# A change to a kernel

A Trainium2 kernel in raw Bass. Each change is traced through the code before it is run; then its result is given, and at the end why.

## The inputs

From the reference program:

~~~python
D_MODEL = 1024
BATCH = 1
SEQ = 512
DEPTH = 2
GRID_W = 64
CTX_LEN = 256
N_MIXERS = 2
N_ATTN_LAYERS = (DEPTH + N_MIXERS - 1) // N_MIXERS
N_GLA_LAYERS = DEPTH // N_MIXERS
RMS_EPS = 1e-6
ATTN_HEAD_DIM = 64
ATTN_HEADS = D_MODEL // ATTN_HEAD_DIM
ATTN_KV_HEADS = 4
ATTN_GROUP = ATTN_HEADS // ATTN_KV_HEADS
WINDOW = 128
ATTN_BLOCK = 128
ATTN_HALO = -(-WINDOW // ATTN_BLOCK) * ATTN_BLOCK
ROPE_THETA = 10000.0
ROPE_AXIS_DIM = ATTN_HEAD_DIM // 2
GLA_HEADS = 4
GLA_KEY_DIM = D_MODEL // 2 // GLA_HEADS
GLA_VAL_DIM = D_MODEL // GLA_HEADS
GLA_GATE_RANK = 16
GLA_GATE_NORM = 16.0
GLA_CHUNK = 64
N_EXPERTS = 16
N_GROUPS = 4
EXPERTS_PER_GROUP = N_EXPERTS // N_GROUPS
TOP_K = 2
D_EXPERT = D_MODEL // 2
MOE_BLOCK = 256
kernel_name = 'hybrid_swa_gla_grouped_moe_dit'
F32 = jnp.float32
_drawn_inputs = setup_inputs
def setup_inputs(seed: int = 0) -> dict:
    key = jax.random.key(seed)
    ks = jax.random.split(key, 23)
    def nrm(k, shape, scale):
        return jax.random.normal(k, shape, F32) * scale
    D = D_MODEL
    qkv_w = ATTN_HEADS * ATTN_HEAD_DIM + 2 * ATTN_KV_HEADS * ATTN_HEAD_DIM
    kd = GLA_HEADS * GLA_KEY_DIM
    vd = GLA_HEADS * GLA_VAL_DIM
    return {
        'x': nrm(ks[0], (BATCH, SEQ, D), 1.0),
        'c': nrm(ks[1], (BATCH, D), 1.0),
        'ctx': nrm(ks[2], (BATCH, CTX_LEN, D), 1.0),
        'c_ctx': nrm(ks[3], (D,), 1.0),
        'ada_w': nrm(ks[4], (DEPTH, D, 6 * D), 0.5 * D ** -0.5),
        'ada_b': nrm(ks[5], (DEPTH, 6 * D), 0.02),
        'norm_mix_g': 1.0 + nrm(ks[6], (DEPTH, D), 0.05),
        'norm_ffn_g': 1.0 + nrm(ks[7], (DEPTH, D), 0.05),
        'final_g': 1.0 + nrm(ks[8], (D,), 0.05),
        'attn_w_qkv': nrm(ks[9], (N_ATTN_LAYERS, D, qkv_w), D ** -0.5),
        'attn_w_o': nrm(ks[10], (N_ATTN_LAYERS, ATTN_HEADS * ATTN_HEAD_DIM, D), (ATTN_HEADS * ATTN_HEAD_DIM) ** -0.5),
        'attn_sinks': nrm(ks[11], (N_ATTN_LAYERS, ATTN_HEADS), 0.5),
        'gla_w_in': nrm(ks[12], (N_GLA_LAYERS, D, 2 * kd + 2 * vd), D ** -0.5),
        'gla_w_a1': nrm(ks[13], (N_GLA_LAYERS, 2, D, GLA_GATE_RANK), D ** -0.5),
        'gla_w_a2': nrm(ks[14], (N_GLA_LAYERS, 2, GLA_GATE_RANK, kd), GLA_GATE_RANK ** -0.5),
        'gla_b_a': nrm(ks[15], (N_GLA_LAYERS, 2, kd), 0.1),
        'gla_norm_g': 1.0 + nrm(ks[16], (N_GLA_LAYERS, GLA_VAL_DIM), 0.05),
        'gla_w_o': nrm(ks[17], (N_GLA_LAYERS, vd, D), vd ** -0.5),
        'router_w': nrm(ks[18], (D, N_EXPERTS), D ** -0.5),
        'router_b': nrm(ks[19], (N_EXPERTS,), 0.01),
        'moe_w_gate': nrm(ks[20], (DEPTH, N_EXPERTS, D, D_EXPERT), D ** -0.5),
        'moe_w_up': nrm(ks[21], (DEPTH, N_EXPERTS, D, D_EXPERT), D ** -0.5),
        'moe_w_down': nrm(ks[22], (DEPTH, N_EXPERTS, D_EXPERT, D), D_EXPERT ** -0.5),
    }
def setup_inputs(seed=0):
    import zlib
    import numpy as np
    out = dict(_drawn_inputs(seed))
    spreads = {}
    factors = {'attn_sinks': 8.0, 'gla_b_a': 3.99, 'gla_norm_g': 3.096}
    for name, (base, spread) in spreads.items():
        noise = np.random.default_rng([zlib.crc32(name.encode()), seed]).standard_normal(out[name].shape)
        drawn = base * np.exp(spread * noise) if base else spread * noise
        out[name] = __import__('jax').numpy.asarray(drawn.astype(out[name].dtype))
    for name, factor in factors.items():
        out[name] = (out[name] * factor).astype(out[name].dtype)
    return out
~~~

## The kernel

This version passes the check below. Parts that the changes do not touch are left out, as marked.

~~~python
from contextlib import ExitStack
import numpy as np
import concourse.bass as bass
from concourse import mybir
from concourse.alu_op_type import AluOpType as ALU
ACT = mybir.ActivationFunctionType
F32 = mybir.dt.float32
I32 = mybir.dt.int32
U32 = mybir.dt.uint32
AX = mybir.AxisListType.X
P = 128
D = 1024
KC = D // P
SEQ, CTX = 512, 256
NL, NX = SEQ // P, CTX // P
NT = NL + NX
GRID_W = 64
EPS = 1e-6
NEG = -1e30
PW = 512
RING = 3
HEADS, HD = 16, 64
HQ = 4
GH, GK, GV = 4, 128, 256
RANK = 16
SUB = 32
NE, NG, EPG = 16, 4, 4
# ... lines 28 to 59 left out
        self.arena, self.at, self.end = arena, at, end
# ... lines 61 to 72 left out
        self.eng, self.sem, self.n, self.base = eng, sem, 0, None
# ... lines 74 to 77 left out
def build(nc, a, out):
    with ExitStack() as ctx:
        sem = lambda name: ctx.enter_context(nc.semaphore(name))
        const_np, coff = constants()
        ncon = const_np.shape[1]
        ARENA = 53100
        arena = ctx.enter_context(nc.sbuf_tensor("arena", [P, ARENA], F32))
        slot_idx = ctx.enter_context(nc.sbuf_tensor("slot_idx", [P, NT * 2], U32))
        table_i = ctx.enter_context(nc.sbuf_tensor("table_i", [P, 32], I32))
        ps = [ctx.enter_context(nc.psum_tensor(f"bank{b}", [P, 512], F32)) for b in range(8)]
        mods = nc.dram_tensor("mods", [2, 2 * 6 * D], F32, kind="Internal").ap()
# ... lines 89 to 92 left out
        X = fixed.take(NT, D)
        rows0 = fixed.at
        rows = fixed.take(6, D)
        hT0 = fixed.at
        hT = fixed.take(KC, NT * P)
# ... lines 98 to 101 left out
        stat = fixed.take(256)
        R0 = fixed.at
        C = lambda k: con[:, coff[k][0]:coff[k][1]]
        ident, ones = C("ident"), C("ones")
        region = lambda at=R0, end=ARENA: Region(arena, at, end)
        ss, ms, rstd = stat[:, 0:32], stat[:, 32:64], stat[:, 64:96]
        r = region()
        hbuf = r.take(2, D)
        junk = r.take(D)
# ... lines 111 to 115 left out
        prob, probT = r.take(2, 640), r.take(2, 640)
# ... lines 117 to 120 left out
        o_tok = region(hT0, R0).take(NT, D)
        oT = qT
        wo_tmp = r.take(512)
        r = region()
        H = r.take(NT, D)
        xg = r.take(D)
        xT = r.take(KC, P)
        sil, hid, hidT, ysb = r.take(DE), r.take(DE), r.take(FC, P), r.take(D)
        comb = r.take(4, D)
        rw = r.take(KC, NE)
        rt = Region(arena, r.at, r.at + 96 * 10 + 200)
        sc, sel, posn, s1, s2, M, t96, t96b, slot = [rt.take(NT, NE) for _ in range(9)]
        gs, gpos, g1, gt = [rt.take(NT, NG) for _ in range(4)]
        c1, c2, slotf = rt.take(NT), rt.take(NT), rt.take(NT, 2)
        r.at = rt.at
# ... lines 136 to 142 stand in the diff
        zq = region(hb_at).take(2, 512)
        a2b = region(hb_at + 1024).take(2, 512)
        ktok, kTg, qTg, Vg, G = r.take(NT, 512), r.take(GH, SEQ), r.take(GH, SEQ), r.take(NT, D), r.take(NL, D)
        xc_at = RING * KC * PW + NL * D
# ... lines 147 to 153 left out
        r3 = region(hb_at, hb_at + 2048)
        qh1, qp = r3.take(SEQ), r3.take(SEQ)
        khat = r3.take(NT, P)
        S_tmp = r3.take(GV)
# ... lines 158 to 165 stand in the diff
        rsg = stat[:, 120:128]
        def ring_panel(slot):
            return ring[:, slot].rearrange("p (k n) -> p k n", k=KC)
        def panel(j):
            return ring_panel(j % RING)
# ... lines 171 to 184 left out
        J_WO0 = ADA + 3
        J_M0 = J_WO0 + 2
        J_GLA = J_M0 + 3
        J_WO1 = J_GLA + 6
        J_M1 = J_WO1 + 2
        consts_loaded, c_loaded, c_silu = sem("consts_loaded"), sem("c_loaded"), sem("c_silu")
        x_in, zeroed, zero_ready = sem("x_in"), sem("zeroed"), sem("zero_ready")
# ... lines 192 to 198 stand in the diff
        qkv_product, z_ready, qkv_turned, qkvT_copied = sem("qkv_product"), sem("z_ready"), sem("qkv_turned"), sem("qkvT_copied")
        scores_done, shift_ready, probs_ready = sem("scores_done"), sem("shift_ready"), sem("probs_ready")
        pa_turned, pb_turned, pa_copied, pb_copied = sem("pa_turned"), sem("pb_turned"), sem("pa_copied"), sem("pb_copied")
        pv_done, sinkarg_ready, sinkexp_ready, o_ready = sem("pv_done"), sem("sinkarg_ready"), sem("sinkexp_ready"), sem("o_ready")
        wo_product, wo_added = [sem("wo_product0"), sem("wo_product1")], [sem("wo_added0"), sem("wo_added1")]
        logits_done, gates_exp, picks_ready, ranks_done = sem("logits_done"), sem("gates_exp"), sem("picks_ready"), sem("ranks_done")
        table_ready, scattered = sem("table_ready"), sem("scattered")
# ... lines 206 to 208 left out
        gathered = [sem("gathered_a"), sem("gathered_b")]
        combined = sem("combined")
        a_product, a_copied, z_product, ln_ready, la_ready = sem("a_product"), sem("a_copied"), sem("z_product"), sem("ln_ready"), sem("la_ready")
        gla_product, gla_evac, gla_turned, glaT_copied, silu_g = sem("gla_product"), sem("gla_evac"), sem("gla_turned"), sem("glaT_copied"), sem("silu_g")
        b_done, b_copied, tails_done, tails_exp = sem("b_done"), sem("b_copied"), sem("tails_done"), sem("tails_exp")
        args_ready, exps_ready, kq_ready, khat_ready = sem("args_ready"), sem("exps_ready"), sem("kq_ready"), sem("khat_ready")
        s_done, s_masked, p_done, state_ready, og_done = sem("s_done"), sem("s_masked"), sem("p_done"), sem("state_ready"), sem("og_done")
        og_sq, og_rstd, og_ready = sem("og_sq"), sem("og_rstd"), sem("og_ready")
        out_stored, ones_row = sem("out_stored"), sem("ones_row")
        SMALL = {"sinks": 16, "router": (48, 144), "gla": 96, "grow1": 112}
        NORM = {"mix0": (list(range(NT)), 0), "ffn0": (list(range(NT)), 6), "mix1": (list(range(NT)), 12),
                "ffn1": (list(range(NL)), 18), "final": (list(range(NL)), 22)}
        TURN = {"mix0": 0, "wo0": 6, "ffn0": 12, "mix1": 18, "wo1": 24, "ffn1": 28}
        MODULE = {"mix0": (0, 0, "norm_mix_g"), "ffn0": (0, 3, "norm_ffn_g"), "mix1": (1, 0, "norm_mix_g"), "ffn1": (1, 3, "norm_ffn_g")}
        ROWSEQ = ["mix0", "ffn0", "mix1", "ffn1", "final"]
        gla_steps = ([(0, t) for t in range(NL)] + [(1, t) for t in range(NT)] + [(n, t) for n in (2, 3) for t in range(NT)]
                     + [(n, t) for n in (4, 5) for t in range(NL)])
        gla_last = [max(m for m, (n, _) in enumerate(gla_steps) if n == k) + 1 for k in range(6)]
        turn_of = {m: i for i, m in enumerate([m for m, (n, t) in enumerate(gla_steps) if n < 2 and t < NL])}
        phases = {}
        def barrier(eng):
            phases[eng.engine] = phases.get(eng.engine, 0) + 1
            eng.drain().then_inc(phase_end, 1)
            eng.wait_ge(phase_end, 4 * phases[eng.engine])
        def wait_panel(eng, j, extra=None):
# ... lines 234 to 237 left out
        def _(sp):
# ... lines 239 to 261 left out
            def experts(l, j0, first_waits, extra):
                s = L[l]
                wg = a["moe_w_gate"][l].rearrange("e (k p) n -> e p k n", p=P)
                wu = a["moe_w_up"][l].rearrange("e (k p) n -> e p k n", p=P)
                wd = a["moe_w_down"][l].rearrange("e (f p) n -> e p f n", p=P)
                for n, w in enumerate((wg, wu, wd)):
                    first_waits[n]()
                    load(j0 + n, w[0], FC if n == 2 else KC)
                sp.wait_ge(table_ready, l + 1)
                nblk = sp.value_load(table_i[0:1, 31:32], min_val=NE, max_val=NE + MAX_EXTRA)
                sp.wait_ge(scattered, 16 * 2 * (NT if l == 0 else NT + NL))
                sp.dma_start(xg, xbuf[0:P, :]).then_inc(s["x_loaded"], 16)
                with sp.Fori(1, nblk) as i:
                    e = sp.value_load(table_i[0:1, bass.ds(i, 1)], min_val=0, max_val=NE - 1)
                    sp.wait_ge(s["x_turned"], i)
                    sp.dma_start(xg, xbuf[bass.ds(i * P, P), :]).then_inc(s["x_loaded"], 16)
                    for n, (w, used) in enumerate(((wg, "gate_done"), (wu, "up_done"), (wd, "down_done"))):
                        sp.wait_ge(s[used], i)
                        src = w[bass.ds(e, 1)].rearrange("o p k n -> (o p) k n")
                        load(j0 + n, src, FC if n == 2 else KC)
# ... lines 282 to 288 stand in the diff
                    sp.wait_ge(L[0][("gate_done", "up_done", "down_done")[n]], n0)
                else:
                    sp.wait_ge(gla_product, gla_last[n - 3])
                load(J_GLA + n, cols(a["gla_w_in"][0], n))
# ... lines 293 to 299 stand in the diff
                sp.dma_start(out[t * P:(t + 1) * P, :], H[:, t]).then_inc(out_stored, 16)
            sp.wait_ge(out_stored, 16 * NL)
        @block.gpsimd
        def _(pool):
# ... lines 304 to 318 left out
                    pool.wait_ge(mods_stored[k], 16 * (js[-1] + 1) // 2)
# ... lines 320 to 356 stand in the diff
                step(nc.gpsimd.tensor_tensor(stat[:, 130:131], C("one"), C("one"), ALU.mult))
                for t in range(T):
                    m = t + (0 if l == 0 else NT)
                    if t >= 2:
                        pool.wait_ge(combined, m - 1)
                    for c in range(2):
                        pool.indirect_dma_start(
# ... lines 364 to 386 stand in the diff
            small(gnrow, a["gla_norm_g"].to_broadcast([P, GV]))
# ... lines 388 to 391 left out
            for n in range(GH * NL):
                pool.wait_ge(og_sq, n + 1)
                step(nc.gpsimd.tensor_scalar(msg[:, n % 8:n % 8 + 1], ssg[:, n % 8:n % 8 + 1], 1.0 / GV, EPS, ALU.mult, ALU.add))
# ... lines 395 to 439 stand in the diff
                        nc.tensor.matmul(ps[5][:, t * NE:(t + 1) * NE], ones, M[:, t2], start=(t2 == 0), stop=False)
                    nc.tensor.matmul(ps[5][:, t * NE:(t + 1) * NE], C("before"), M[:, t], start=(t == 0), stop=True)
                mm = product(ps[6][:, 0:NE], lambda t: ones, lambda t: M[:, t], T)
                mm.then_inc(ranks_done, 1)
                barrier(pe)
                nblk = pe.value_load(table_i[0:1, 31:32], min_val=NE, max_val=NE + MAX_EXTRA)
                gp, up, dp = panel(j0), panel(j0 + 1), down_panel(j0 + 2)
                def turn_block():
                    for k in range(KC):
                        mm = nc.tensor.transpose(ps[k // 4][:, (k % 4) * P:(k % 4 + 1) * P], xg[:, k * P:(k + 1) * P], ident)
                    mm.then_inc(s["x_turned"], 1)
                pe.wait_ge(s["x_loaded"], 16)
                turn_block()
                with pe.Fori(0, nblk) as i:
                    i16 = i * 16 if extra is None else i * 16 + extra
                    pe.wait_ge(s["xT_act"], i + 1)
                    pe.wait_ge(s["xT_dve"], i + 1)
                    wait_panel(pe, j0, i16)
                    product(ps[2][:], lambda k: xT[:, k, :], lambda k: gp[:, k, :]).then_inc(s["gate_done"], 1)
                    wait_panel(pe, j0 + 1, i16)
                    product(ps[3][:], lambda k: xT[:, k, :], lambda k: up[:, k, :]).then_inc(s["up_done"], 1)
                    pe.wait_ge(s["x_loaded"], i * 16 + 32)
                    turn_block()
                    pe.wait_ge(s["hid_ready"], i + 1)
                    for f in range(FC):
                        mm = nc.tensor.transpose(ps[4][:, f * P:(f + 1) * P], hid[:, f * P:(f + 1) * P], ident)
                    mm.then_inc(s["hid_turned"], 1)
                    pe.wait_ge(s["hidT_ready"], i + 1)
                    wait_panel(pe, j0 + 2, i16)
                    product(ps[5][:], lambda f: hidT[:, f, :], lambda f: dp[:, f, 0:512], FC)
                    product(ps[6][:], lambda f: hidT[:, f, :], lambda f: dp[:, f, 512:1024], FC).then_inc(s["down_done"], 1)
                barrier(pe)
                return nblk
# ... lines 473 to 484 left out
            def ada_fold(j):
# ... lines 486 to 488 left out
                nc.tensor.matmul(ps[6 + j % 2][0:2, :], C("fold"), ada_sum, start=True, stop=True).then_inc(mods_product, 1)
            for j in range(ADA0 + 1):
                if j < ADA0:
                    ada_terms(j)
# ... lines 493 to 499 stand in the diff
                pe.wait_ge(z_ready, m + 1)
# ... lines 501 to 568 left out
            for u in range(U + 2):
# ... lines 570 to 572 left out
                    turn_probs(u - 1)
# ... lines 574 to 587 stand in the diff
                product(ps[2 * d][0:RANK, :], lambda k: wa1[:, k, d * RANK:(d + 1) * RANK], lambda k: hT[:, k, 0:SEQ])
                product(ps[2 * d + 1][0:RANK, 0:CTX], lambda k: wa1[:, k, d * RANK:(d + 1) * RANK],
                        lambda k: hT[:, k, SEQ:SEQ + CTX]).then_inc(a_product, 1)
# ... lines 591 to 619 left out
            for u in range(2 * GH):
# ... lines 621 to 651 left out
                if d == 1:
                    pe.wait_ge(s_masked, u + 1)
                    pe.wait_ge(state_ready, 5 * (u + 1))
                    for t in range(NL):
# ... lines 656 to 660 left out
                        for dd in range(2):
                            nc.tensor.matmul(o, qh[dd][:, t * P:(t + 1) * P], S[dd][:, t, :], start=(dd == 0), stop=False)
# ... lines 663 to 673 stand in the diff
            step = Steps(act, act_steps)
# ... lines 675 to 705 stand in the diff
                    return nc.scalar.copy(xT[:, 0:4, :], ps[0][:].rearrange("p (k n) -> p k n", k=4))
                act.wait_ge(s["x_turned"], 1)
                copy_xT().then_inc(s["xT_act"], 1)
                with act.Fori(0, nblk) as i:
                    act.wait_ge(s["gate_done"], i + 1)
                    nc.scalar.activation(sil, ps[2][:], ACT.Silu).then_inc(s["sil_ready"], 1)
                    act.wait_ge(s["x_turned"], i + 2)
                    copy_xT().then_inc(s["xT_act"], 1)
                    act.wait_ge(s["hid_turned"], i + 1)
                    nc.scalar.copy(hidT.rearrange("p f n -> p (f n)"), ps[4][:]).then_inc(s["hidT_ready"], 1)
                    act.wait_ge(s["down_done"], i + 1)
                    nc.scalar.copy(ysb[:, 0:512], ps[5][:]).then_inc(s["y0_ready"], 1)
                    act.wait_ge(s["y0_ready"], i + 1)
                    act.wait_ge(s["y1_ready"], i + 1)
# ... lines 720 to 725 stand in the diff
                    act.wait_ge(mods_product, j)
                nc.scalar.copy(ada_sum, ps[4 + j % 2][:]).then_inc(ada_copied, 1)
            for j in range(ADA0):
# ... lines 729 to 736 stand in the diff
                copy_ada(ADA0 + m)
                act.wait_ge(qkv_turned, m + 1)
                if n < 2:
                    ins = nc.scalar.copy(qT[:, 4 * n:4 * n + 4, t * P:(t + 1) * P], ps[2 + m % 2][:].rearrange("p (k n) -> p k n", k=4))
# ... lines 741 to 750 left out
            for u in range(U + 1):
# ... lines 752 to 769 left out
                if u >= 1:
# ... lines 771 to 776 left out
                    nc.scalar.copy(probT[:, v % 2, 0:na], ps[4][:, 0:na]).then_inc(pa_copied, 1)
                    if v % HQ == HQ - 1:
                        hh = v // HQ
                        sv = att[:, hh % 2]
# ... lines 781 to 791 stand in the diff
                act.wait_ge(a_product, d + 1)
                nc.scalar.copy(aT[0:RANK, d, 0:SEQ], ps[2 * d][0:RANK, :]).then_inc(a_copied, 1)
                nc.scalar.copy(aT[0:RANK, d, SEQ:SEQ + CTX], ps[2 * d + 1][0:RANK, 0:CTX]).then_inc(a_copied, 1)
# ... lines 795 to 813 left out
            for u in range(2 * GH):
# ... lines 815 to 838 left out
                if d == 1:
                    for t in range(NL):
# ... lines 841 to 843 left out
                            act.wait_ge(og_ready, k - 7)
# ... lines 845 to 854 stand in the diff
            dve.wait_ge(c_silu, 1)
            dve.wait_ge(consts_loaded, 16)
            step(nc.vector.tensor_scalar(csil, csil, 1.0, None, ALU.add))
# ... lines 858 to 862 left out
            def add_bias(j):
# ... lines 864 to 867 left out
                nc.vector.tensor_tensor(ada_out[0:2, j % 2], ps[6 + j % 2][0:2, :], ada_bias[0:2, j % 2], ALU.add).then_inc(mods_added, 1)
            for j in range(ADA0):
# ... lines 870 to 909 stand in the diff
                    step(nc.vector.tensor_tensor(pos[:, :, dl:4], pos[:, :, dl:4], g[:, :, 0:4 - dl], ALU.add))
                    step(nc.vector.tensor_tensor(pos[:, :, 0:4 - dl], pos[:, :, 0:4 - dl], g[:, :, 0:4 - dl], ALU.subtract))
            def route(l):
                T = NT if l == 0 else NL
# ... lines 914 to 972 left out
                for c, s in enumerate((s1, s2)):
                    step(tt(fl(t96), fl(slot), fl(s), ALU.mult))
                    step(nc.vector.tensor_reduce(slotf[:, 0:T, c], t96[:, 0:T], AX, ALU.add))
# ... lines 976 to 978 left out
# ... lines 979 to 986 stand in the diff
                def copy_xT():
                    return nc.vector.tensor_copy(xT[:, 4:8, :], ps[1][:].rearrange("p (k n) -> p k n", k=4))
                dve.wait_ge(s["x_turned"], 1)
                copy_xT().then_inc(s["xT_dve"], 1)
                with dve.Fori(0, nblk) as i:
                    dve.wait_ge(s["sil_ready"], i + 1)
                    dve.wait_ge(s["up_done"], i + 1)
                    nc.vector.tensor_tensor(hid, sil, ps[3][:], ALU.mult).then_inc(s["hid_ready"], 1)
                    dve.wait_ge(s["x_turned"], i + 2)
# ... lines 996 to 1016 stand in the diff
# ... lines 1017 to 1046 left out
            for u in range(U + 2):
# ... lines 1048 to 1078 left out
                if u >= 2 and (u - 2) % HQ == HQ - 1:
# ... lines 1080 to 1090 left out
                    half = HD * (gq % 2)
                    nc.vector.tensor_tensor(o_tok[:, tv, gq * 256:(gq + 1) * 256].rearrange("p (h d) -> p h d", h=HQ),
# ... lines 1093 to 1103 stand in the diff
                t, d = divmod(n, 2)
# ... lines 1105 to 1128 left out
            for u in range(2 * GH):
# ... lines 1130 to 1175 left out
                if d == 1:
                    for t in range(NL):
                        k = h * NL + t
                        dve.wait_ge(og_rstd, k + 1)
                        g = G[:, t, h * GV:(h + 1) * GV]
                        nc.vector.scalar_tensor_tensor(out=g, in0=ps[6 + k % 2][:, 0:GV], scalar=rsg[:, k % 8:k % 8 + 1], in1=g,
                                                       op0=ALU.mult, op1=ALU.mult).then_inc(og_ready, 1)
# ... lines 1183 to 1192 stand in the diff
    import concourse.bacc as bacc
# ... lines 1194 to 1206 left out
~~~

## The check

Each version is built for the chip and then run in the instruction-level simulator with its race detector on. The run must end, and the outputs must be finite and agree with the reference within bounds. A version can fail by a data race, a semaphore race, a deadlock, NaN or inf, wrong values, a read of memory that it has not written, or a refusal by the build. The simulator fills memory that was never written with NaN and refuses most reads of bytes that still belong to an earlier tile. The race detector takes semaphore waits and drains, with what follows from them, as order. Queue order serves between TensorE's matmuls and transposes, except in the row-tile case below; on another engine it does not order a compute instruction's write after an earlier compute instruction's read, whatever the distance. It also counts as data races, when nothing orders them, two engines on one PSUM bank and 32-partition quadrant, reads included; two matmuls from different row tiles of one tiling mode into one bank and quadrant; and two Pool instructions in which different Q7 cores both read or both write the same 16 partitions, the cores being counted from each operand's start partition. A wait on an engine's compute instruction covers its earlier compute instructions. Most reads of SBUF or PSUM bytes last written under another tensor's name are refused, padding included.

## Change 1, to the kernel above

~~~diff
--- before.py
+++ after.py
@@ -136,7 +136,6 @@
         cnt, ext, incl, t16, ovb, tab = [r.take(NE) for _ in range(5)] + [r.take(32)]
         big = r.take(MAX_EXTRA, NE)
         rbrow = r.take(NE)
-        junk2 = comb[:, 0]
         r = region()
         hb_at = r.at
         r.take(2, D)
@@ -158,8 +157,11 @@
         r4 = Region(arena, xc_at, xc_at + 2048)
         S = [r4.take(NL, GV) for _ in range(2)]
         qh, scT = [qh0, qh1], [scT0, scT1]
-        r5 = region(hT0, R0)
+        r5 = region(R0 + 9216, R0 + 15360)
         oTg, grow1, wo_tmp1 = r5.take(KC, SEQ), r5.take(D), r5.take(512)
+        gain = arena[:, R0:R0 + D]
+        junks = {"mix0": junk, "mix1": junk, "ffn0": probT.rearrange("p a b -> p (a b)")[:, 0:D],
+                 "ffn1": arena[:, R0 + 5120:R0 + 5120 + D], "final": xg}
         dec = stat[:, 96:104]
         ssg = stat[:, 104:112]
         msg = stat[:, 112:120]
@@ -192,7 +194,7 @@
         panel_loaded = [sem(f"panel_loaded{s}") for s in range(RING)]
         ada_partial, ada_copied, mods_product, mods_added = sem("ada_partial"), sem("ada_copied"), sem("mods_product"), sem("mods_added")
         mods_stored, bias_loaded = [sem("mods_stored0"), sem("mods_stored1")], [sem("bias_loaded0"), sem("bias_loaded1")]
-        rows_loaded, rows_ready, small_loaded = sem("rows_loaded"), sem("rows_ready"), sem("small_loaded")
+        rows_loaded, gates_loaded, small_loaded = sem("rows_loaded"), sem("gates_loaded"), sem("small_loaded")
         phase_end = sem("phase_end")
         sumsq_ready, rstd_ready, normed, h_turned, hT_copied = sem("sumsq_ready"), sem("rstd_ready"), sem("normed"), sem("h_turned"), sem("hT_copied")
         act_steps, dve_steps, pool_steps = sem("act_steps"), sem("dve_steps"), sem("pool_steps")
@@ -282,7 +284,7 @@
                 sp.wait_ge(s["x_turned"], nblk)
                 sp.dma_start(xg, xbuf[bass.ds(nblk * P, P), :]).then_inc(s["x_loaded"], 16)
                 return nblk
-            n0 = experts(0, J_M0, [lambda: sp.wait_ge(qkv_product, 3 * NT), lambda: sp.wait_ge(wo_product[0], NT),
+            n0 = experts(0, J_M0, [lambda: sp.wait_ge(qkv_product, 3 * NT), lambda: sp.wait_ge(wo_product[0], 2 * NT),
                                    lambda: sp.wait_ge(wo_product[0], 2 * NT)], None)
             for n in range(6):
                 if n < 3:
@@ -293,7 +295,7 @@
             for n in range(2):
                 sp.wait_ge(gla_product, gla_last[3 + n])
                 load(J_WO1 + n, cols(a["gla_w_o"][0], n))
-            experts(1, J_M1, [lambda: sp.wait_ge(gla_product, gla_last[5]), lambda: sp.wait_ge(wo_product[1], NL),
+            experts(1, J_M1, [lambda: sp.wait_ge(gla_product, gla_last[5]), lambda: sp.wait_ge(wo_product[1], 2 * NL),
                               lambda: sp.wait_ge(wo_product[1], 2 * NL)], n0)
             for t in range(NL):
                 sp.wait_ge(normed, NORM["final"][1] + t + 1)
@@ -320,37 +322,47 @@
             load_bias(0)
             load_bias(1)
             store_mods(range(ADA0))
-            def row_loads(name, gates):
-                l, part, gain = MODULE[name]
+            def row_loads(name):
+                l, part, gain_in = MODULE[name]
                 for stream in range(2):
                     for n, q in enumerate((part + 1, part)):
                         src = mods[stream:stream + 1, (l * 6 + q) * D:(l * 6 + q + 1) * D]
                         pool.dma_start(rows[:, 2 * stream + n], src.to_broadcast([P, D])).then_inc(rows_loaded, 16)
-                gr = a[gain][l:l + 1, :].to_broadcast([P, D])
-                pool.dma_start(arena[:, hT0:hT0 + D], gr).then_inc(rows_loaded, 16)
-                if gates:
-                    for stream in range(2):
-                        src = mods[stream:stream + 1, (l * 6 + part + 2) * D:(l * 6 + part + 3) * D]
-                        pool.dma_start(rows[:, 4 + stream], src.to_broadcast([P, D])).then_inc(rows_loaded, 16)
-            def rstds(name):
-                tiles, q0 = NORM[name]
-                for q in range(q0, q0 + len(tiles)):
-                    pool.wait_ge(sumsq_ready, q + 1)
-                    step(nc.gpsimd.tensor_scalar(ms[:, q:q + 1], ss[:, q:q + 1], 1.0 / D, EPS, ALU.mult, ALU.add))
-                    nc.gpsimd.tensor_tensor(rstd[:, q:q + 1], ms[:, q:q + 1], C("neghalf"), ALU.pow).then_inc(rstd_ready, 1)
+                pool.dma_start(gain, a[gain_in][l:l + 1, :].to_broadcast([P, D])).then_inc(rows_loaded, 16)
+            def gate_loads(name):
+                l, part, _ = MODULE[name]
+                for stream in range(2):
+                    src = mods[stream:stream + 1, (l * 6 + part + 2) * D:(l * 6 + part + 3) * D]
+                    pool.dma_start(rows[:, 4 + stream], src.to_broadcast([P, D])).then_inc(gates_loaded, 16)
+            def rstd_tile(name, t):
+                q = NORM[name][1] + t
+                pool.wait_ge(sumsq_ready, q + 1)
+                step(nc.gpsimd.tensor_scalar(ms[:, q:q + 1], ss[:, q:q + 1], 1.0 / D, EPS, ALU.mult, ALU.add))
+                nc.gpsimd.tensor_tensor(rstd[:, q:q + 1], ms[:, q:q + 1], C("neghalf"), ALU.pow).then_inc(rstd_ready, 1)
             def small(dst, src):
                 pool.dma_start(dst, src).then_inc(small_loaded, 16)
             def experts(l):
                 T = NT if l == 0 else NL
+                pool.wait_ge(h_turned, TURN[f"wo{l}"] + T)
                 small(rw, a["router_w"].rearrange("(k p) e -> p k e", p=P))
                 small(rbrow, a["router_b"].unsqueeze(0).to_broadcast([P, NE]))
-                rstds(f"ffn{l}")
+                for t in range(T):
+                    rstd_tile(f"ffn{l}", t)
+                pool.wait_ge(wo_added[l], 2 * T)
+                gate_loads(f"ffn{l}")
                 pool.wait_ge(table_ready, l + 1)
                 for t in range(T):
                     for c in range(2):
                         pool.indirect_dma_start(
                             out=xbuf[:, :], out_offset=bass.IndirectOffsetOnAxis(ap=slot_idx[:, 2 * t + c:2 * t + c + 1], axis=0),
                             in_=H[:, t], in_offset=None).then_inc(scattered, 16)
+                barrier(pool)
+                nxt = "mix1" if l == 0 else "final"
+                pool.wait_ge(scattered, 16 * 2 * (NT if l == 0 else NT + NL))
+                if l == 0:
+                    row_loads("mix1")
+                else:
+                    pool.dma_start(rows[:, 0], a["final_g"].unsqueeze(0).to_broadcast([P, D])).then_inc(rows_loaded, 16)
                 barrier(pool)
                 nblk = pool.value_load(table_i[0:1, 31:32], min_val=NE, max_val=NE + MAX_EXTRA)
                 pool.wait_ge(L[l]["y_stored"], nblk * 16)
@@ -364,23 +376,25 @@
                             out=comb[:, 2 * (t % 2) + c], out_offset=None, in_=ybuf[:, :],
                             in_offset=bass.IndirectOffsetOnAxis(ap=slot_idx[:, 2 * t + c:2 * t + c + 1], axis=0)
                         ).then_inc(gathered[t % 2], 16)
-                barrier(pool)
+                    if t >= 2:
+                        rstd_tile(nxt, t - 2)
+                rstd_tile(nxt, T - 2)
+                rstd_tile(nxt, T - 1)
             barrier(pool)
-            row_loads("mix0", True)
+            row_loads("mix0")
+            gate_loads("mix0")
             step(nc.gpsimd.memset(kT, 0.0))
-            rstds("mix0")
+            for t in range(NT):
+                rstd_tile("mix0", t)
             barrier(pool)
             store_mods(range(ADA0, ADA))
             nc.gpsimd.memset(rows[:, 0], 0.0).then_inc(zero_ready, 1)
             small(sinkrow[:, 0:HEADS], a["attn_sinks"].to_broadcast([P, HEADS]))
             barrier(pool)
             barrier(pool)
-            barrier(pool)
             pool.wait_ge(zeroed, 16 * 2)
-            row_loads("ffn0", True)
+            row_loads("ffn0")
             experts(0)
-            row_loads("mix1", False)
-            rstds("mix1")
             barrier(pool)
             small(wa1, a["wa1"])
             small(a2b[0:RANK + 1], a["a2b"])
@@ -395,45 +409,50 @@
                 nc.gpsimd.tensor_tensor(rsg[:, n % 8:n % 8 + 1], msg[:, n % 8:n % 8 + 1], C("neghalf"), ALU.pow).then_inc(og_rstd, 1)
             barrier(pool)
             small(grow1, mods[0:1, (6 + 2) * D:(6 + 3) * D].to_broadcast([P, D]))
-            barrier(pool)
-            row_loads("ffn1", True)
+            row_loads("ffn1")
             experts(1)
-            pool.dma_start(rows[:, 0], a["final_g"].unsqueeze(0).to_broadcast([P, D])).then_inc(rows_loaded, 16)
-            rstds("final")
         @block.tensor
         def _(pe):
-            def turn_tiles(name, src, ready_sem, ready0, T):
-                for t in range(T):
-                    g = TURN[name] + t
-                    if ready_sem is not None:
-                        pe.wait_ge(ready_sem, ready0 + t + 1)
-                    if t >= 2:
-                        pe.wait_ge(hT_copied, g - 1)
-                    for k in range(KC):
-                        mm = nc.tensor.transpose(ps[2 * (t % 2) + k // 4][:, (k % 4) * P:(k % 4 + 1) * P],
-                                                 src(t)[:, k * P:(k + 1) * P], ident)
-                    mm.then_inc(h_turned, 1)
+            def turn_tile(name, src, t, ready=None):
+                g = TURN[name] + t
+                if ready is not None:
+                    pe.wait_ge(ready, NORM[name][1] + t + 1)
+                if g >= 2:
+                    pe.wait_ge(hT_copied, g - 1)
+                for k in range(KC):
+                    mm = nc.tensor.transpose(ps[2 * (g % 2) + k // 4][:, (k % 4) * P:(k % 4 + 1) * P],
+                                             src[:, k * P:(k + 1) * P], ident)
+                mm.then_inc(h_turned, 1)
             def product(bank, lhsT, rhs, n=KC):
                 for k in range(n):
                     mm = nc.tensor.matmul(bank, lhsT(k), rhs(k), start=(k == 0), stop=(k == n - 1))
                 return mm
-            def out_project(l, oTx, T, j0, extra):
+            def out_project(l, src, oTx, T, j0, extra):
+                for t in range(T):
+                    turn_tile(f"wo{l}", src[:, t], t)
                 for n in range(2):
                     wait_panel(pe, j0 + n, extra)
-                    for t in range(T):
-                        m = n * T + t
-                        if m >= 4:
-                            pe.wait_ge(wo_added[l], m - 3)
-                        product(ps[4 + m % 4][:], lambda k: oTx[:, k, t * P:(t + 1) * P],
-                                lambda k: panel(j0 + n)[:, k, :]).then_inc(wo_product[l], 1)
+                for t in range(T + 2):
+                    if t < T:
+                        pe.wait_ge(hT_copied, TURN[f"wo{l}"] + t + 1)
+                        for n in range(2):
+                            m = 2 * t + n
+                            if m >= 3:
+                                pe.wait_ge(wo_added[l], m - 2)
+                            product(ps[4 + m % 3][:], lambda k: oTx[:, k, t * P:(t + 1) * P],
+                                    lambda k: panel(j0 + n)[:, k, :]).then_inc(wo_product[l], 1)
+                    if 1 <= t <= T:
+                        turn_tile(f"ffn{l}", H[:, t - 1], t - 1, normed)
+                    if t >= 2:
+                        v = t - 2
+                        if v == 0:
+                            pe.wait_ge(small_loaded, SMALL["router"][l])
+                        pe.wait_ge(hT_copied, TURN[f"ffn{l}"] + v + 1)
+                        mm = product(ps[7][:, v * NE:(v + 1) * NE], lambda k: hT[:, k, v * P:(v + 1) * P], lambda k: rw[:, k, :])
+                mm.then_inc(logits_done, 1)
             def experts(l, j0, extra):
                 T = NT if l == 0 else NL
                 s = L[l]
-                pe.wait_ge(small_loaded, SMALL["router"][l])
-                pe.wait_ge(hT_copied, TURN[f"ffn{l}"] + T)
-                for t in range(T):
-                    mm = product(ps[4][:, t * NE:(t + 1) * NE], lambda k: hT[:, k, t * P:(t + 1) * P], lambda k: rw[:, k, :])
-                mm.then_inc(logits_done, 1)
                 pe.wait_ge(picks_ready, l + 1)
                 for t in range(T):
                     for t2 in range(t):
@@ -493,7 +512,8 @@
                 if j >= 1:
                     ada_fold(j - 1)
             barrier(pe)
-            turn_tiles("mix0", lambda t: hbuf[:, t % 2], normed, NORM["mix0"][1], NT)
+            for t in range(NT):
+                turn_tile("mix0", hbuf[:, t % 2], t, normed)
             barrier(pe)
             def turn_z(m):
                 n = m // NT
@@ -574,14 +594,11 @@
                 if u >= 2:
                     values(u - 2)
             barrier(pe)
-            turn_tiles("wo0", lambda t: o_tok[:, t], None, 0, NT)
-            pe.wait_ge(hT_copied, TURN["wo0"] + NT)
-            out_project(0, oT, NT, J_WO0, None)
-            barrier(pe)
-            turn_tiles("ffn0", lambda t: H[:, t], normed, NORM["ffn0"][1], NT)
+            out_project(0, o_tok, oT, NT, J_WO0, None)
             n0 = experts(0, J_M0, None)
             extra = n0 * 16 - 16
-            turn_tiles("mix1", lambda t: hbuf[:, t % 2], normed, NORM["mix1"][1], NT)
+            for t in range(NT):
+                turn_tile("mix1", hbuf[:, t % 2], t, normed)
             barrier(pe)
             pe.wait_ge(small_loaded, SMALL["gla"])
             for d in range(2):
@@ -663,11 +680,7 @@
                             mm = nc.tensor.matmul(o, scT[dd][:, t, :], v, start=False, stop=(dd == 1))
                         mm.then_inc(og_done, 1)
             barrier(pe)
-            turn_tiles("wo1", lambda t: G[:, t], None, 0, NL)
-            pe.wait_ge(hT_copied, TURN["wo1"] + NL)
-            out_project(1, oTg, NL, J_WO1, extra)
-            barrier(pe)
-            turn_tiles("ffn1", lambda t: H[:, t], normed, NORM["ffn1"][1], NL)
+            out_project(1, G, oTg, NL, J_WO1, extra)
             experts(1, J_M1, extra)
         @block.scalar
         def _(act):
@@ -675,31 +688,29 @@
             act.wait_ge(c_loaded, 16)
             act.wait_ge(consts_loaded, 16)
             nc.scalar.activation(csil, cT, ACT.Exp, scale=-1.0).then_inc(c_silu, 1)
-            def squares(name):
-                tiles, q0 = NORM[name]
-                jk = junk if name.startswith("mix") else junk2
-                for t in tiles:
-                    q = q0 + t
-                    nc.scalar.activation(jk, X[:, t], ACT.Square, accum_out=ss[:, q:q + 1]).then_inc(sumsq_ready, 1)
-                    act.wait_ge(sumsq_ready, q + 1)
-            def copy_turned(name, dst, T):
-                for t in range(T):
-                    g = TURN[name] + t
-                    act.wait_ge(h_turned, g + 1)
-                    for half in range(2):
-                        ins = nc.scalar.copy(dst[:, 4 * half:4 * half + 4, t * P:(t + 1) * P],
-                                             ps[2 * (t % 2) + half][:].rearrange("p (k n) -> p k n", k=4))
-                        if half:
-                            ins.then_inc(hT_copied, 1)
-                        else:
-                            step(ins)
+            def square_tile(name, t):
+                q = NORM[name][1] + t
+                nc.scalar.activation(junks[name], X[:, t], ACT.Square, accum_out=ss[:, q:q + 1]).then_inc(sumsq_ready, 1)
+                act.wait_ge(sumsq_ready, q + 1)
+            def copy_turned(name, dst, t):
+                g = TURN[name] + t
+                act.wait_ge(h_turned, g + 1)
+                step(nc.scalar.copy(dst[:, 0:4, t * P:(t + 1) * P], ps[2 * (g % 2)][:].rearrange("p (k n) -> p k n", k=4)))
+                nc.scalar.copy(dst[:, 4:8, t * P:(t + 1) * P],
+                               ps[2 * (g % 2) + 1][:].rearrange("p (k n) -> p k n", k=4)).then_inc(hT_copied, 1)
             def experts(l):
                 s = L[l]
-                squares(f"ffn{l}")
-                copy_turned(f"ffn{l}", hT, NT if l == 0 else NL)
                 T = NT if l == 0 else NL
+                for t in range(T):
+                    copy_turned(f"wo{l}", oT if l == 0 else oTg, t)
+                for t in range(T + 1):
+                    if t < T:
+                        act.wait_ge(wo_added[l], 2 * (t + 1))
+                        square_tile(f"ffn{l}", t)
+                    if t >= 1:
+                        copy_turned(f"ffn{l}", hT, t - 1)
                 act.wait_ge(logits_done, l + 1)
-                nc.scalar.activation(sc[:, 0:T].rearrange("p a b -> p (a b)"), ps[4][:, 0:T * NE], ACT.Exp, scale=-1.0).then_inc(gates_exp, 1)
+                nc.scalar.activation(sc[:, 0:T].rearrange("p a b -> p (a b)"), ps[7][:, 0:T * NE], ACT.Exp, scale=-1.0).then_inc(gates_exp, 1)
                 barrier(act)
                 nblk = act.value_load(table_i[0:1, 31:32], min_val=NE, max_val=NE + MAX_EXTRA)
                 def copy_xT():
@@ -720,6 +731,14 @@
                     act.dma_start(ybuf[bass.ds(i * P, P), :], ysb).then_inc(s["y_stored"], 16)
                     act.wait_ge(s["y_stored"], i * 16 + 16)
                 barrier(act)
+                nxt = "mix1" if l == 0 else "final"
+                for t in range(T):
+                    act.wait_ge(combined, t + 1 + (0 if l == 0 else NT))
+                    square_tile(nxt, t)
+                    if l == 0 and t >= 1:
+                        copy_turned("mix1", hT, t - 1)
+                if l == 0:
+                    copy_turned("mix1", hT, T - 1)
             def copy_ada(j):
                 act.wait_ge(ada_partial, j + 1)
                 if j >= 1:
@@ -729,8 +748,10 @@
                 copy_ada(j)
             barrier(act)
             act.wait_ge(x_in, 16 * NT)
-            squares("mix0")
-            copy_turned("mix0", hT, NT)
+            for t in range(NT):
+                square_tile("mix0", t)
+            for t in range(NT):
+                copy_turned("mix0", hT, t)
             barrier(act)
             for m in range(3 * NT):
                 n, t = divmod(m, NT)
@@ -781,11 +802,7 @@
                         act.wait_ge(sinkarg_ready, hh + 1)
                         nc.scalar.activation(sv[:, 32:32 + HQ], sv[:, 32:32 + HQ], ACT.Exp).then_inc(sinkexp_ready, 1)
             barrier(act)
-            copy_turned("wo0", oT, NT)
-            barrier(act)
             experts(0)
-            squares("mix1")
-            copy_turned("mix1", hT, NT)
             barrier(act)
             act.wait_ge(ones_row, 1)
             for d in range(2):
@@ -845,10 +862,7 @@
                         nc.scalar.activation(S[1][:, t, :], ps[6 + k % 2][:, 0:GV], ACT.Square, accum_out=ssg[:, k % 8:k % 8 + 1]).then_inc(og_sq, 1)
                         act.wait_ge(og_sq, k + 1)
             barrier(act)
-            copy_turned("wo1", oTg, NL)
-            barrier(act)
             experts(1)
-            squares("final")
         @block.vector
         def _(dve):
             step = Steps(dve, dve_steps)
@@ -870,40 +884,41 @@
                 add_bias(j)
             barrier(dve)
             rowcount = [0]
-            def prepare_rows(name, gates):
-                rowcount[0] += 5 + 2 * gates
+            def prepare_rows(name):
+                rowcount[0] += 5
                 dve.wait_ge(rows_loaded, 16 * rowcount[0])
                 for stream in range(2):
                     step(nc.vector.scalar_tensor_tensor(out=rows[:, 2 * stream], in0=rows[:, 2 * stream], scalar=1.0,
-                                                        in1=arena[:, hT0:hT0 + D], op0=ALU.add, op1=ALU.mult))
-                nc.vector.memset(stat[:, 128:129], 0.0).then_inc(rows_ready, 1)
-            def norms(name):
-                tiles, q0 = NORM[name]
-                for t in tiles:
-                    q = q0 + t
-                    st = 0 if t < NL else 1
-                    dve.wait_ge(rstd_ready, q + 1)
-                    if name.startswith("mix"):
-                        if t >= 2:
-                            dve.wait_ge(h_turned, TURN[name] + t - 1)
-                        h = hbuf[:, t % 2]
+                                                        in1=gain, op0=ALU.add, op1=ALU.mult))
+            def norm_tile(name, t):
+                q = NORM[name][1] + t
+                st = 0 if t < NL else 1
+                dve.wait_ge(rstd_ready, q + 1)
+                if name == "final":
+                    nc.vector.scalar_tensor_tensor(out=H[:, t], in0=X[:, t], scalar=rstd[:, q:q + 1], in1=rows[:, 0],
+                                                   op0=ALU.mult, op1=ALU.mult).then_inc(normed, 1)
+                    return
+                h = H[:, t]
+                if name.startswith("mix"):
+                    h = hbuf[:, t % 2]
+                    if t >= 2:
+                        dve.wait_ge(h_turned, TURN[name] + t - 1)
+                step(nc.vector.scalar_tensor_tensor(out=h, in0=X[:, t], scalar=rstd[:, q:q + 1], in1=rows[:, 2 * st],
+                                                    op0=ALU.mult, op1=ALU.mult))
+                nc.vector.tensor_tensor(h, h, rows[:, 2 * st + 1], ALU.add).then_inc(normed, 1)
+            def out_project(l, T, grow, tmp):
+                for t in range(T + 1):
+                    for n in range(2 if t < T else 0):
+                        m = 2 * t + n
+                        dve.wait_ge(wo_product[l], m + 1)
+                        step(nc.vector.tensor_tensor(tmp, ps[4 + m % 3][:], grow(t)[:, n * 512:(n + 1) * 512], ALU.mult))
+                        xs = X[:, t, n * 512:(n + 1) * 512]
+                        nc.vector.tensor_tensor(xs, xs, tmp, ALU.add).then_inc(wo_added[l], 1)
+                        dve.wait_ge(wo_added[l], m + 1)
+                    if t == 0:
+                        prepare_rows(f"ffn{l}")
                     else:
-                        h = H[:, t]
-                    if name == "final":
-                        nc.vector.scalar_tensor_tensor(out=h, in0=X[:, t], scalar=rstd[:, q:q + 1], in1=rows[:, 0],
-                                                       op0=ALU.mult, op1=ALU.mult).then_inc(normed, 1)
-                        continue
-                    step(nc.vector.scalar_tensor_tensor(out=h, in0=X[:, t], scalar=rstd[:, q:q + 1], in1=rows[:, 2 * st],
-                                                        op0=ALU.mult, op1=ALU.mult))
-                    nc.vector.tensor_tensor(h, h, rows[:, 2 * st + 1], ALU.add).then_inc(normed, 1)
-            def out_project(l, T, grow, tmp):
-                for m in range(2 * T):
-                    n, t = divmod(m, T)
-                    dve.wait_ge(wo_product[l], m + 1)
-                    step(nc.vector.tensor_tensor(tmp, ps[4 + m % 4][:], grow(t)[:, n * 512:(n + 1) * 512], ALU.mult))
-                    xs = X[:, t, n * 512:(n + 1) * 512]
-                    nc.vector.tensor_tensor(xs, xs, tmp, ALU.add).then_inc(wo_added[l], 1)
-                    dve.wait_ge(wo_added[l], m + 1)
+                        norm_tile(f"ffn{l}", t - 1)
             def places(pos, s, g):
                 for dl in (1, 2, 3):
                     step(nc.vector.tensor_tensor(g[:, :, 0:4 - dl], s[:, :, 0:4 - dl], s[:, :, dl:4], ALU.is_ge))
@@ -979,8 +994,6 @@
             def experts(l):
                 s = L[l]
                 T = NT if l == 0 else NL
-                prepare_rows(f"ffn{l}", True)
-                norms(f"ffn{l}")
                 route(l)
                 barrier(dve)
                 nblk = dve.value_load(table_i[0:1, 31:32], min_val=NE, max_val=NE + MAX_EXTRA)
@@ -996,21 +1009,30 @@
                     copy_xT().then_inc(s["xT_dve"], 1)
                     dve.wait_ge(s["down_done"], i + 1)
                     nc.vector.tensor_copy(ysb[:, 512:1024], ps[6][:]).then_inc(s["y1_ready"], 1)
-                for t in range(T):
-                    m = t + (0 if l == 0 else NT)
-                    base = 0 if l == 0 else 3 * 32
-                    dve.wait_ge(gathered[t % 2], base + 32 * (t // 2 + 1))
-                    ya, yb = comb[:, 2 * (t % 2)], comb[:, 2 * (t % 2) + 1]
-                    grow = rows[:, 4 if t < NL else 5]
-                    step(nc.vector.tensor_scalar(ya, ya, c1[:, t:t + 1], None, ALU.mult))
-                    step(nc.vector.scalar_tensor_tensor(out=ya, in0=yb, scalar=c2[:, t:t + 1], in1=ya, op0=ALU.mult, op1=ALU.add))
-                    step(nc.vector.tensor_tensor(ya, ya, grow, ALU.mult))
-                    nc.vector.tensor_tensor(X[:, t], X[:, t], ya, ALU.add).then_inc(combined, 1)
-                    dve.wait_ge(combined, m + 1)
                 barrier(dve)
+                dve.wait_ge(gates_loaded, 32 * (l + 2))
+                if l == 0:
+                    prepare_rows("mix1")
+                else:
+                    dve.wait_ge(rows_loaded, 16 * (rowcount[0] + 1))
+                for t in range(T + 1):
+                    if t < T:
+                        m = t + (0 if l == 0 else NT)
+                        base = 0 if l == 0 else 3 * 32
+                        dve.wait_ge(gathered[t % 2], base + 32 * (t // 2 + 1))
+                        ya, yb = comb[:, 2 * (t % 2)], comb[:, 2 * (t % 2) + 1]
+                        grow = rows[:, 4 if t < NL else 5]
+                        step(nc.vector.tensor_scalar(ya, ya, c1[:, t:t + 1], None, ALU.mult))
+                        step(nc.vector.scalar_tensor_tensor(out=ya, in0=yb, scalar=c2[:, t:t + 1], in1=ya, op0=ALU.mult, op1=ALU.add))
+                        step(nc.vector.tensor_tensor(ya, ya, grow, ALU.mult))
+                        nc.vector.tensor_tensor(X[:, t], X[:, t], ya, ALU.add).then_inc(combined, 1)
+                        dve.wait_ge(combined, m + 1)
+                    if t >= 1:
+                        norm_tile("mix1" if l == 0 else "final", t - 1)
             dve.wait_ge(x_in, 16 * NT)
-            prepare_rows("mix0", True)
-            norms("mix0")
+            prepare_rows("mix0")
+            for t in range(NT):
+                norm_tile("mix0", t)
             barrier(dve)
             for m in range(3 * NT):
                 n, t = divmod(m, NT)
@@ -1093,11 +1115,9 @@
                                             ps[6 + hh % 2][:].rearrange("p (h d) -> p h d", h=HQ)[:, :, half:half + HD],
                                             sv[:, 48:48 + HQ].unsqueeze(2).to_broadcast([P, HQ, HD]), ALU.mult).then_inc(o_ready, 1)
             barrier(dve)
+            dve.wait_ge(gates_loaded, 32)
             out_project(0, NT, lambda t: rows[:, 4 if t < NL else 5], wo_tmp)
-            barrier(dve)
             experts(0)
-            prepare_rows("mix1", False)
-            norms("mix1")
             barrier(dve)
             nc.vector.memset(aT[0:32], 1.0).then_inc(ones_row, 1)
             for n in range(2 * NT):
@@ -1183,10 +1203,7 @@
             barrier(dve)
             dve.wait_ge(small_loaded, SMALL["grow1"])
             out_project(1, NL, lambda t: grow1, wo_tmp1)
-            barrier(dve)
             experts(1)
-            dve.wait_ge(rows_loaded, 16 * (rowcount[0] + 1))
-            norms("final")
 _INS = ["x", "ctx", "ada_w", "ada_b", "norm_mix_g", "norm_ffn_g", "final_g", "attn_w_qkv", "attn_w_o", "attn_sinks",
         "gla_w_in", "gla_norm_g", "gla_w_o", "router_w", "router_b", "moe_w_gate", "moe_w_up", "moe_w_down"]
 def kernel(**inputs):
~~~

### Trace

1. Hunks in order.
   - Layout: `junk2` goes; `r5` moves to R0+9216; `gain` is R0..R0+1024; `junks` is added.
   - Semaphores: `rows_ready` out, `gates_loaded` in.
   - SP: the `wo_product` waits for the second MoE panel become 2·NT and 2·NL.
   - Pool: loads split into `row_loads` and `gate_loads`; `rstd_tile`; `experts` gains an `h_turned` wait, an earlier second barrier and next-norm work; a barrier after `grow1` and one before `zeroed` are removed.
   - PE: `turn_tile` uses bank pair g%2; `out_project` uses banks 4 to 6 and puts logits in bank 7.
   - ACT and DVE: squares, copies and norms become per tile; barriers around `out_project` are removed; the final norm moves into `experts`.

2. Do barrier counts still agree? From the ada barrier on, Pool has 1 (start), 2 (mix0), 3 (after sinks), 4, A, B, then one before `wa1`. PE has ada, mix0, qkv, attention, A, B and the one after mix1. ACT and DVE show the same set where printed. In layer 1 each has the barrier after GLA, then A and B. Each waits `4 * phases`, so the counts match and no hang comes from here.

3. Layer 1 addresses, relative to R0. `H` is 0..6144, `xg` 6144..7168, `xT` ..8192, `sil`, `hid` and `hidT` ..9728, `ysb` ..10752, `comb` ..14848, `rw` 14848..14976. The new `r5` gives `oTg` 9216..13312, `grow1` ..14336, `wo_tmp1` ..14848, which ends exactly at `rw`. With 2048 taken first, `ktok` is ..5120, `kTg` ..7168, `qTg` ..9216, `Vg` ..15360, `G` from 15360. So `oTg` overlays dead `Vg` and not `G`. `rbrow` lies past 15960, inside `G`; its load waits `h_turned, TURN["wo1"] + T` = 32-4 = 28, which covers all reads of `G` by the turns. Disjoint or ordered.

4. `gain` shares bytes with `H[:,0]` and `hbuf[:,0]`. In ffn, `prepare_rows` runs at t==0 and `norm_tile` of tile 0 runs at t==1, both on DVE with `step` between. For mix1, Pool waits `scattered` 16·12 = 192 before `row_loads("mix1")`, so the DMA reads of `H` have landed, and barrier A covers PE's reads. Ordered. Final: `rows[:,0]` is loaded after barrier A and the scatter wait; DVE waits 16·(20+1) = 336, so overwriting `H` is safe too.

5. Turn banks. Starts are 0, 6, 12, 18, 24, 28, all even. For g=12 (tile ffn0/0) the wait is `hT_copied` 11, which is the copy of g=10, the previous user of banks 0 and 1. At g=13 the wait is 12; at the last, g=31, it is 30. Matches.

6. Product banks: m=0,1,2 take banks 4,5,6 with no wait; m=3 takes 4 and waits `wo_added` 1; m=7 takes 5 and waits 5, the add of m=4; m=11 takes 6 and waits 9. Logits sit alone in bank 7, each group complete before the next `start`. The PSUM page says a first matmul clears bits and not data, so finished columns stay. ACT reads bank 7 only after `logits_done`. No conflict.

7. Does the interleaving deadlock? Layer 0, first trips: PE turns all six wo tiles, fed by ACT copies. PE t=0 issues m=0,1; t=1 issues m=2,3 and waits `normed` 7. DVE adds 0..3, then tile 0's norm waits `rstd_ready` 7, which Pool makes from `sumsq_ready` 7, which ACT makes after `wo_added` 2. At t=2 PE issues m=4,5 before turning tile 1; DVE needs just those. ACT's square of tile 2 waits `wo_added` 6, met by those products. Last: t=6 turns tile 5, DVE's t=6 norms it; t=7 does only logits. Progress all through.

8. Ring slots: J_M0+1 shares with J_WO0, and both wo panels are now read until product 2·NT, as SP waits. J_M1+1 likewise, 2·NL = 8. Fine.

9. `gates_loaded`: mix0 gives 32, ffn0 64, ffn1 96. DVE waits 32 before `out_project(0)`. Can ffn0's gate loads meet that wait? They follow `wo_added[l], 2 * T`, made by DVE after it. No. Later waits are 64 and 96, each the full total so far. `rows_loaded` totals 80, 160, 240, 320, 336 also have every increment issued before them needed.

10. `small_loaded`: sinks 16, router 48, gla 96, grow1 112, router again 144. DVE in layer 1 runs `dve.wait_ge(small_loaded, SMALL["grow1"])`, that is 112. Can a different increment meet it? Pool now runs `small(grow1, ...)`, `row_loads("ffn1")`, then in `experts(1)` `pool.wait_ge(h_turned, 28)`, `small(rw, ...)`, `small(rbrow, ...)`. Nothing on Pool waits for `grow1` to land. The removed barrier stood between `small(grow1)` and those loads, and DVE reached it only after its 112 wait and all of `out_project`.

11. Does `h_turned` 28 restore that? The wo1 turns on PE wait only `hT_copied`; ACT's `copy_turned("wo1", ...)` waits only `h_turned`. Neither depends on DVE's 112 wait or on `grow1`. So from 96, the 16 of `rw` or a mixture from `grow1`, `rw` and `rbrow` can bring the count to 112 with `grow1` not landed. The DMA page states that DMAs of one issuing engine do not complete in order and warns of this case of two in flight on one semaphore. Queue order on Pool is therefore no closure. DVE's read of `grow1` could then be stale as well, but the wait is the first thing at fault.

12. The layer 0 counterpart: sinks' 16 is consumed in attention before the barrier that precedes `experts(0)`. PE's router wait at 48 needs both loads. PE's `SMALL["router"][1]` = 144 is the full total. Only the 112 wait is open.

13. Layer 0 overlays: `oT = qT` is now read while `H` is written, and `junks["ffn0"]` lies in `probT`; the takes placing these are left out, so no finding rests on them. `o_tok` and `hT` share hT0; ffn copies come after all wo turns in PE order, through `h_turned`.

14. Weighing: capacity, banks, ring and deadlock checks hold where visible. The one shown fault is the wait for 112 on `small_loaded`, unordered against the `rw` and `rbrow` increments since the barrier went. A possible layer 0 overlap is unproven. The forecast is that the race detector reports a semaphore race at `small_loaded`.

Verdict before the run: it fails with a semaphore race (chance of passing: 9 in 100).

### Result

The version failed with a semaphore race.

~~~text
SemaphoreRace: Pool (I-643) increments semaphore 119:small_loaded from 112 to 128 and is not ordered after DVE (I-8353)'s wait for it >= 112, which can be met by Pool (I-636) (incremented it to 112) and also by this update: on hardware the wait may pass after either.
~~~

## Trying a fix

Steps 10 and 11 found it: I-636 is the `grow1` load, reaching 112; I-643 is the `rw` load, 112 to 128; I-8353 is DVE's `SMALL["grow1"]` wait. A Pool wait for 112 before `experts(1)` orders both router increments behind the counted ones, without restoring the barrier.

~~~diff
--- before.py
+++ after.py
@@ -411,4 +411,5 @@
             small(grow1, mods[0:1, (6 + 2) * D:(6 + 3) * D].to_broadcast([P, D]))
             row_loads("ffn1")
+            pool.wait_ge(small_loaded, SMALL["grow1"])
             experts(1)
         @block.tensor
~~~

When Pool passes 112, `grow1` and every earlier small load have landed, and `rw` and `rbrow` are issued only afterwards, so neither can stand in for `grow1` in DVE's wait. Pool waits for its own issued DMA, which depends on no later work, so no deadlock follows, and no count or address changes. The remaining risk is a fault hidden behind this one, chiefly the layer 0 overlays of `H` on `oT`, whose placement is left out. Chance of passing: 77 in 100.

The patched version passed the check.

The run confirms that one Pool wait for 112 closes the race and that the layer 0 overlays, a doubt left open for lack of their lines, hide no fault from the check; the patched version was not run on a chip. The patch cures the fault. It adds one order: Pool cannot issue the `rw` and `rbrow` loads until `grow1` has landed. A semaphore for `grow1` alone would also do.

## Why change 1 failed

For a wait for at least a count, an increment that it does not count is safe if it is ordered after the wait, or after the increments that the wait counted. The message tests this rule. Before the change, the removed barrier supplied the first order. The patch supplies the second.

A chip could be harmed too: by the Trainium skill's DMA page, two DMAs in flight on one semaphore can let a wait pass early, so DVE could multiply by stale `grow1`. That reading is not run.

The trace in hindsight. The forecast was right. Steps 10 and 11 decided it, and both hold. Step 1 says that barriers around `out_project` are removed; the diff removes only the one after it in each layer and keeps the one before it. Step 3's "inside `G`" for `rbrow` rests on `MAX_EXTRA`, which is not printed; step 12's sinks wait in attention rests on left-out lines; step 13 left the `qT` and `probT` overlays open. The patched version keeps all of these unchanged, so its pass shows that none of them makes a fault for the check. It does not prove the placements, and it settles nothing for the chip.

To carry over. When a barrier is removed between loads that share one counting semaphore, check each intermediate-value wait: for the wait to stay at that value, the next increment must be issued only after that wait has passed or after the counted loads have landed; a semaphore for the load alone would also do.
